# A change to a kernel

A Trainium2 kernel in raw Bass. Each change is traced through the code before it is run; then its result is given, and at the end why.

## The inputs

From the reference program:

~~~python
D_MODEL = 1024
BATCH = 1
SEQ = 1024
DEPTH = 1
DEC_BATCH = 8
DEC_SEQ = 1
PAST_LEN = 8192
PAGE_SIZE = 128
POOL_WIDTH = D_MODEL // 2
POOL_WINDOWS = (2, 4, 8, 16)
N_POOL_GROUPS = len(POOL_WINDOWS)
POOL_GROUP_DIM = POOL_WIDTH // N_POOL_GROUPS
POOL_STATE_LEN = max(POOL_WINDOWS) - 1
N_HEADS = 8
QK_NOPE_DIM = 64
QK_ROPE_DIM = 32
QK_HEAD_DIM = QK_NOPE_DIM + QK_ROPE_DIM
V_HEAD_DIM = 64
MLA_WIDTH = N_HEADS * V_HEAD_DIM
Q_LORA_RANK = 384
KV_LORA_RANK = 256
MIX_WIDTH = POOL_WIDTH + MLA_WIDTH
IN_WIDTH = POOL_WIDTH + Q_LORA_RANK + KV_LORA_RANK + QK_ROPE_DIM
D_FF = 2816
CONV_WIDTH = 3
CONV_STATE_LEN = CONV_WIDTH - 1
ROPE_BASE = 10000.0
RMS_EPS = 1e-6
Q_BLOCK = 128
kernel_name = "hymba_pool_mla_convffn_step"
~~~

The reference program's inputs, by name, type and shape:

~~~text
x_prompt: float32 [1, 1024, 1024]
x_sample: float32 [8, 1, 1024]
cache_ckv: float32 [1, 640, 128, 256]
cache_kpe: float32 [1, 640, 128, 32]
state_pool: float32 [1, 8, 15, 512]
state_conv: float32 [1, 8, 2, 2816]
page_table: int32 [8, 64]
g_mix: float32 [1, 1024]
w_in: float32 [1, 1024, 1184]
g_q_a: float32 [1, 384]
w_uq: float32 [1, 384, 768]
g_qn: float32 [1, 80]
g_kv_a: float32 [1, 256]
w_uk: float32 [1, 256, 8, 64]
g_kn: float32 [1, 80]
w_uv: float32 [1, 256, 8, 64]
w_pool: float32 [1, 4, 128, 128]
s_pool: float32 [1, 512]
g_out: float32 [1, 1024]
w_o: float32 [1, 1024, 1024]
g_ffn: float32 [1, 1024]
w_gate: float32 [1, 1024, 2816]
w_up: float32 [1, 1024, 2816]
conv_w: float32 [1, 3, 2816]
conv_b: float32 [1, 2816]
w_down: float32 [1, 2816, 1024]
~~~

## The kernel

This version passes the check below. Parts that the changes do not touch are left out, as marked.

~~~python
from contextlib import ExitStack
import math
import numpy as np
import concourse.bass as bass
from concourse import mybir
F32 = mybir.dt.float32
F32R = mybir.dt.float32r
I32 = mybir.dt.int32
ALU = mybir.AluOpType
ACT = mybir.ActivationFunctionType
AX = mybir.AxisListType
P = 128
D = 1024
DC = D // P
SEQ = 1024
NB = 8
PAST = 8192
# ... lines 18 to 20 left out
PT = NT - 1
PW = D // 2
WINDOWS = (2, 4, 8, 16)
HIST = max(WINDOWS) - 1
NH, DN, DR, DV = 8, 64, 32, 64
DH = DN + DR
HR = DR // 2
# ... lines 28 to 33 left out
EPS = 1e-6
SCALE = DH ** -0.5
ROPE_BASE = 10000.0
# ... lines 37 to 39 left out
def row_broadcast(ap, n):
    return bass.AP(ap.tensor, ap.offset, [[0, P], [1, n]])
# ... lines 42 to 55 left out
    def sb(self, name, shape, dt=F32, side="left"):
        return self.stack.enter_context(self.nc.sbuf_tensor(f"{self.tag}_{name}", shape, dt, side=side))
    def at(self, name, shape, dt, offset):
        return self.nc.alloc_sbuf_tensor_at(f"{self.tag}_{name}", shape, dt, offset=offset)
    def ps(self, name, shape, dt=F32):
        return self.stack.enter_context(self.nc.psum_tensor(f"{self.tag}_{name}", shape, dt))
    def sem(self, name):
        return SEMAPHORES.alloc(self.nc, f"{self.tag}_{name}")
POST = [(0, 1, 0) for _ in range(NT)]
class Steps:
    def __init__(self, eng, sem, base=None):
        self.eng, self.sem, self.n, self.base = eng, sem, 0, base
    def __call__(self, ins):
        self.n += 1
        ins.then_inc(self.sem, 1)
        self.wait(self.n)
    def mark(self, ins):
        self.n += 1
        ins.then_inc(self.sem, 1)
        return self.n
    def wait(self, n):
        self.eng.wait_ge(self.sem, n if self.base is None else self.base + n)
def newton_rsqrt(dve, step, out, mean, guess, tmp):
    step(dve.tensor_tensor(tmp, guess, guess, ALU.mult))
    step(dve.tensor_tensor(tmp, tmp, mean, ALU.mult))
    step(dve.tensor_scalar(tmp, tmp, -0.5, 1.5, ALU.mult, ALU.add))
    return dve.tensor_tensor(out, tmp, guess, ALU.mult)
# ... lines 83 to 104 left out
        rot = c.sb("rot", [P, 4, HR])
# ... lines 106 to 118 left out
        mean = keep.room[:, 5 * D + PW:6 * D].rearrange("p (g t) -> p g t", g=4)
# ... lines 120 to 124 left out
        keep.counts = c.at("counts", [P, 4, 16], F32, free_raw + 4480)
        averaged, counts_in = keep.averaged, keep.counts_in = c.sem("averaged"), c.sem("counts_in")
# ... lines 127 to 135 left out
        act_step, dve_step, pool_step = c.sem("act_step"), c.sem("dve_step"), c.sem("pool_step")
# ... lines 137 to 148 left out
        keep.projected, keep.u_out, keep.kpe_out, keep.state_kept = projected, u_out, kpe_out, state_kept
        keep.u_kept, keep.q_kept, keep.kv_kept, keep.w_kv_in = u_kept, q_kept, kv_kept, w_kv_in
        keep.q_turned, keep.kv_turned, keep.stored_kv = q_turned, kv_turned, stored_kv
        keep.roped, keep.w_lo_done, keep.pages_in = roped, w_lo_done, pages_in
# ... lines 153 to 514 left out
        self.nc, self.io, self.keep, self.T, self.out = nc, io, keep, tr, out
        self.w_uq = c.at("w_uq", [P, RQ // P, NH * DH], F32, keep.base)
        at, piece = keep.heads_at, 4 * DH
# ... lines 518 to 537 left out
        at = keep.spare_at
        lat_hi1 = c.at("lat_hi1", [P, 5, P], F32R, at)
        at += 4 * 5 * P
        self.ss = place("ss", [P, 2, NH])
        self.mean, self.log, self.guess, self.rs = (place(n, [P, 2 * NH]) for n in ("mean", "log", "guess", "rs"))
# ... lines 543 to 554 left out
        self.rot = spare[:, q_size:q_size + 4 * NH * HR].rearrange("p (n h d) -> p n h d", n=4, h=NH)
# ... lines 556 to 560 left out
        self.squared, self.summed, self.guessed = c.sem("squared"), c.sem("summed"), c.sem("guessed")
        self.q_scaled, self.k_ready, self.rotated = c.sem("q_scaled"), c.sem("k_ready"), c.sem("rotated")
        self.act_step, self.dve_step, self.pool_step = c.sem("act_step"), c.sem("dve_step"), c.sem("pool_step")
        self.gains = c.sem("gains")
        self.averaged, self.sample_d = keep.averaged, c.sem("sample_d")
        self.NCONST = 8
        keep.mask_in = c.sem("mask_in")
# ... lines 568 to 581 left out
        nc, io, keep, consts = self.nc, self.io, self.keep, self.consts
# ... lines 583 to 594 left out
        nc, keep, w_uk, w_uq = self.nc, self.keep, self.keep.w_uk, self.w_uq
# ... lines 596 to 638 left out
        nc, keep, T, number, units = self.nc, self.keep, self.T, self.number, self.units
# ... lines 640 to 691 left out
        nc, keep, G = self.nc, self.keep, 4 * DH
# ... lines 693 to 703 left out
        for sem in (self.keep.q_kept, self.keep.kv_kept):
# ... lines 705 to 711 left out
        nc, keep, T, number = self.nc, self.keep, self.T, self.number
        sq_q, sq_k, sq_e, kpe_ss, s_pool = self.sq_q, self.sq_k, self.sq_e, self.kpe_ss, self.s_pool
        step = Steps(act, self.act_step)
# ... lines 715 to 801 left out
        nc, keep = self.nc, self.keep
        sq_q, sq_k, kpe_ss, ss, mean, log, guess, rs = (self.sq_q, self.sq_k, self.kpe_ss, self.ss, self.mean, self.log,
                                                        self.guess, self.rs)
        g_row, q_nat, k_nat, s_sum = self.g_row, self.q_nat, self.k_nat, self.s_sum
        step = Steps(dve, self.dve_step)
# ... lines 807 to 882 left out
        nc, keep, q_nat, rot = self.nc, self.keep, self.q_nat, self.rot
        step = Steps(pool, self.pool_step)
# ... lines 885 to 899 left out
def attend_prompt(nc, io, keep):
    with ExitStack() as stack:
# ... lines 902 to 906 left out
        total = c.sb("total", [P, 2])
        inv = c.sb("inv", [P, 2])
        S = c.ps("S", [P, 2, SEQ])
        T = c.ps("T", [P, 2, 512])
        O = c.ps("O", [P, 2, 512])
        scored, masked, maxed, exped, normed = (c.sem(n) for n in ("scored", "masked", "maxed", "exped", "normed"))
# ... lines 913 to 916 left out
            c.sem("mirror_step"), c.sem("norm_guessed"), c.sem("arm_made"), c.sem("arm_guessed"), c.sem("mirror_made"))
# ... lines 918 to 927 stand in the diff
# ... lines 928 to 930 left out
        for n, (hp, i, e) in enumerate(items):
# ... lines 932 to 942 left out
        def _(sp):
            sp.dma_start(keep.mixed_dram[:, 0:4, :], keep.mixT[:, 0:4, :]).then_inc(keep.mixed_stored, 16)
            for hp in range(NH // 2):
                sp.wait_ge(out_kept, PT * (hp + 1))
                sp.dma_start(keep.mixed_dram[:, 4 + hp, 0:SEQ], keep.mixT[:, 4 + hp, 0:SEQ]).then_inc(keep.mixed_stored, 16)
        @block.gpsimd
        def _(pool):
            step = Steps(pool, mirror_step)
            first = keep.v_row[:, :, 0]
            gather(nc, io, keep, 0, (0,))
# ... lines 953 to 962 stand in the diff
            nc.gpsimd.tensor_tensor(keep.s_new[0:NB], mine, off, ALU.add)
            pool.wait_ge(norm_guessed, 1)
            step(newton_rsqrt(nc.gpsimd, step, stat[STEP], stat[SQUARE], stat[GUESS], stat[LOG]))
# ... lines 966 to 989 left out
            for ck in range(2):
                nc.gpsimd.tensor_tensor(keep.fresh[:, 0, ck, :].rearrange("p (h d) -> p h d", h=NH),
                                        keep.w_mirror.rearrange("p (h d) -> p h d", h=NH),
                                        keep.u[:, ck, 0, :].unsqueeze(2).to_broadcast([P, NH, DN]), ALU.mult)\
                  .then_inc(made_step, 1)
                pool.wait_ge(made_step, ck + 1)
                nc.gpsimd.tensor_tensor(keep.fresh[:, 0, ck, :], keep.fresh[:, 0, ck, :], keep.w_uk[:, ck, :], ALU.add)\
                  .then_inc(w_made, 1)
            for ck in range(2):
                pool.wait_ge(w_hi_set, ck + 1)
# ... lines 1000 to 1005 stand in the diff
# ... lines 1006 to 1014 left out
            def prepare(u):
# ... lines 1016 to 1018 left out
                if what == "w":
                    for j in range(4):
                        h, ck = divmod(4 * k + j, 2)
                        last = nc.tensor.transpose(t[0:DN, j * P:(j + 1) * P], keep.w_uk[:, ck, h * DN:(h + 1) * DN],
# ... lines 1023 to 1033 stand in the diff
                        for h in range(NH):
                            last = nc.tensor.matmul(t[:, (ck * NH + h) * NB:(ck * NH + h + 1) * NB], w_ukT[ck][:, h, :],
                                                    mirrorT[:, h, :], start=True, stop=True)
# ... lines 1037 to 1117 left out
        def _(act):
# ... lines 1119 to 1148 left out
            def keep_prepared(u):
# ... lines 1150 to 1152 left out
                if what == "w":
                    for ck in range(2):
# ... lines 1155 to 1165 stand in the diff
                last.then_inc(kept, 1)
            def split_w(ck):
                act.wait_ge(w_made, ck + 1)
                nc.scalar.activation(keep.w_hi[:, 0, ck, :], keep.fresh[:, 0, ck, :], ACT.Copy).then_inc(w_hi_set, 1)
# ... lines 1170 to 1186 left out
CHUNK = P * 8
CHUNKS = PAST // CHUNK
TILES = PAST // P
PAIRS = TILES // 2
WIDE = NH * DN
RING = CHUNKS * 3 // 2
RAWS = (TILES + 1) * NH
CELLS = RAWS + 2 * TILES * NH + TILES
EXTRA = 2 * D - CELLS
XS = 3
HALF_AT = tuple(n for n in range(19, PAIRS) if n != 28)
# ... lines 1198 to 1209 stand in the diff
            nc.gpsimd.indirect_dma_start(dst, None, rows, at).then_inc(keep.slot_in[s], 16)
def cache_and_merge(nc, io, keep):
    START, PACE = 36, 7
    with ExitStack() as stack:
        c = Ctx(nc, stack, "ca")
        slot_in = keep.slot_in
        lat, kpe = keep.lat, keep.kpe_ring
# ... lines 1217 to 1235 left out
        small = split + 8 * D
# ... lines 1237 to 1239 left out
        top_of = [small + 4 * EXTRA]
        def after(name, shape):
            n = 4 * int(np.prod(shape[1:]))
            top_of.append(top_of[-1] + (n + 31) // 32 * 32)
            return c.at(name, shape, F32, top_of[-2])
        cells = after("cells", [P, 2, CELLS])
# ... lines 1246 to 1256 stand in the diff
        peak = after("peak", [NH, 1])
# ... lines 1258 to 1268 stand in the diff
        eps, mix_mean, mix_log, mix_guess, r_mix, x_mean, x_log, x_guess, r_x1, ssx = (
# ... lines 1270 to 1275 left out
        TT, KP, CT = banks[:, 4:6, :], banks[:, 6, :], banks[:, 7, :]
        topT, spread = CT[0:NH, RK:RK + P], CT[:, RK + P:RK + P + NH]
        OUT, T = KS, TT
# ... lines 1279 to 1289 stand in the diff
        totalled = c.sem("totalled")
        top_turned, peaked, diag_set, top_spread = (c.sem("top_turned"), c.sem("peaked"), c.sem("diag_set"),
                                                    c.sem("top_spread"))
        complete, pool_step = c.sem("complete"), c.sem("pool_step")
        act_step, pe_summed = c.sem("act_step"), c.sem("pe_summed")
        kpe_squared = keep.kpe_squared = c.sem("kpe_squared")
        w_in, w_made, w_hi_set, w_step = (c.sem(n) for n in ("w_in", "w_made", "w_hi_set", "w_step"))
# ... lines 1297 to 1320 left out
        keep.half_done, keep.h_lo_done, keep.x1_half, keep.x1_stored = half_done, h_lo_done, x1_half, stored
        keep.tiles_stored = [16 * len(range(n, NT, XS)) for n in range(XS)]
# ... lines 1323 to 1326 left out
        def _(sp):
            def load_m(i):
# ... lines 1329 to 1339 stand in the diff
            sp.wait_ge(keep.mixed_stored, 16 * (1 + NH // 2))
            load_m(0)
            sp.wait_ge(probs_done, NB - 1)
            for j in range(2 * DC):
                k, g = divmod(j, 2)
                if j >= 2:
                    sp.wait_ge(w_o_lo_done, j - 1)
                sp.dma_start(w_raw[g][:], io["w_o"][0, k * P:(k + 1) * P, g * 512:(g + 1) * 512]).then_inc(w_o_in[g], 16)
            sp.wait_ge(summed, NB * TILES)
            sp.wait_ge(pe_summed, NB * CHUNKS)
            load_m(1)
            load_x(0)
            load_m(2)
            for i in range(1, XS):
# ... lines 1354 to 1356 left out
            sp.wait_ge(complete, NB)
# ... lines 1358 to 1380 left out
        PARTS = ((0, TILES * 3 // 4), (TILES * 3 // 4, TILES))
        def sequences(eng, body, last=None):
            for b in range(NB):
                body(b % 2, b, b // 2)
        @block.gpsimd
        def _(pool):
            def chunk_sums(i):
                n = width(i)
                pool.wait_ge(mix_squared, i + 1)
# ... lines 1390 to 1437 stand in the diff
        @block.tensor
        def _(pe):
            def chunk_in(par, r, n):
                pe.wait_ge(slot_in[par * CHUNKS + n], r * 32 + 32)
# ... lines 1442 to 1461 left out
            def keys(par, b, n):
                pe.wait_ge(lo_done, b * PAIRS + n + 1)
                for t in range(2):
                    if n >= 1 or b > 0:
                        pe.wait_ge(scored, b * TILES + 2 * n + t - 1)
                    terms = [(x, w, ck) for ck in range(2) for x, w in ((hi, w_hi), (hi, w_lo), (lo, w_hi))]
                    for m, (x, w, ck) in enumerate(terms):
# ... lines 1469 to 1487 stand in the diff
                    pe.wait_ge(ctx_out, b)
                for t in range(TILES + 1):
                    q = t % 4
                    v = lat[par][t // 8][:, (t % 8) * RK:(t % 8 + 1) * RK] if t < TILES else keep.ckv_s[:]
                    last = nc.tensor.matmul(CT[q * 32:q * 32 + NH, 0:RK], probs[:, t, :], v, start=(t < 4),
                                            stop=(t >= TILES - 3))
                last.then_inc(weighted, 1)
            def sequence(par, b, r):
                first, final = (b == n for n in (0, NB - 1))
# ... lines 1497 to 1506 stand in the diff
                        spread_top(b - 1)
                    if n == 18 and not first:
                        weigh(1 - par, b - 1)
                    if n + 1 < PAIRS:
                        turn(par, b, r, n + 1)
# ... lines 1512 to 1526 stand in the diff
            def project(i, a):
# ... lines 1528 to 1612 left out
        def _(act):
            def sequence(par, b, r):
                later = b > 0
                for n in range(PAIRS):
                    act.wait_ge(turned, b * PAIRS + n + 1)
                    if n >= 2 or later:
                        act.wait_ge(keyed, b * TILES + 2 * n - 2)
                    nc.scalar.activation(hi[:, n % 2], TT[:, n % 2, :].rearrange("p (t c k) -> p t c k", t=2, c=2),
                                         ACT.Copy).then_inc(hi_done, 1)
                    if n == 3 and later:
                        guess_norms(b - 1)
                    if n == 27 and b == NB - 1:
                        guess_norms(b, 0, *PARTS[0])
                    if n == 16 and later:
                        exp(1 - par, b - 1)
                    if n >= 1:
                        squares(par, b, n - 1)
# ... lines 1630 to 1636 stand in the diff
                        if n in HALF_AT:
                            split_w_o(HALF_AT.index(n))
                        if n == 25:
                            square_mixed(0)
                        if n == 26:
                            split_mixed(0)
# ... lines 1643 to 1676 left out
            def hidden_hi(i):
# ... lines 1678 to 1680 left out
                if i == PT:
                    act.wait_ge(h_turned, 2 * i + 1)
                    nc.scalar.activation(keep.h_hi[:, :, SEQ:TOK], T[:, 0, 0:DC * NB].rearrange("p (c t) -> p c t", t=NB),
                                         ACT.Copy).then_inc(h_hi_done, 1)
                    return
                for u in range(2):
                    act.wait_ge(h_turned, 2 * i + u + 1)
# ... lines 1688 to 1698 stand in the diff
                  .then_inc(kpe_squared, 1)
            def squares(par, b, n):
                for t in range(2):
                    act.wait_ge(keyed, b * TILES + 2 * n + t + 1)
                    if n >= 1 or b > 0:
                        act.wait_ge(summed, b * TILES + 2 * n + t - 1)
                    nc.scalar.activation(SQ[:, t, :], KK[:, t, :], ACT.Square).then_inc(squared, 1)
            def split_w(b, ck):
                act.wait_ge(w_made, 2 * (b - 1) + ck + 1)
# ... lines 1708 to 1714 stand in the diff
                act.wait_ge(shifted, b + 1)
                if b > 0:
                    act.wait_ge(weighted, b)
                nc.scalar.activation(probs[:], raw[:, par], ACT.Exp).then_inc(probs_done, 1)
# ... lines 1719 to 1748 left out
        def _(dve):
# ... lines 1750 to 1758 left out
            def refresh_sum(b, ck):
                dve.wait_ge(w_step, 2 * (b - 1) + ck + 1)
                nc.vector.tensor_tensor(fresh[:, b % 2, ck, :], fresh[:, b % 2, ck, :], keep.w_uk[:, ck, :], ALU.add)\
                  .then_inc(w_made, 1)
            def refresh_lo(b, ck):
                dve.wait_ge(w_hi_set, 2 * (b - 1) + ck + 1)
# ... lines 1765 to 1777 stand in the diff
                    dve.wait_ge(hi_done, b * PAIRS + n + 1)
                    if n >= 2 or later:
                        dve.wait_ge(keyed, b * TILES + 2 * n - 2)
                    nc.vector.tensor_tensor(lo[:, n % 2], TT[:, n % 2, :].rearrange("p (t c k) -> p t c k", t=2, c=2),
                                            hi[:, n % 2].bitcast(F32), ALU.subtract).then_inc(lo_done, 1)
                    if n == 0 and later:
                        sums(1 - par, b - 1, PAIRS - 1)
                    if n in FRESH_AT and b < NB - 1:
# ... lines 1786 to 1799 stand in the diff
                        if n in HALF_AT:
                            split_w_o(HALF_AT.index(n))
                        if n == 28:
                            split_mixed(0)
# ... lines 1804 to 1870 left out
            def sums(par, b, n, tiles=(0, 1)):
                for t in tiles:
                    dve.wait_ge(squared, b * TILES + 2 * n + t + 1)
                    nc.vector.tensor_tensor(raw[:, par, 2 * n + t, :], KK[:, t, :].rearrange("p (h d) -> p h d", d=DN)[:, :, 0],
# ... lines 1875 to 1885 stand in the diff
            def tail(par, b, n):
                if n == TOP_AT:
                    dve.wait_ge(complete, b + 1)
                    nc.vector.tensor_reduce(top[:], raw[:, par].rearrange("p t h -> p h t"), AX.X, ALU.max)\
                      .then_inc(maxed, 1)
                elif n == PEAK_AT:
                    dve.wait_ge(top_turned, b + 1)
                    nc.vector.tensor_reduce(peak[:], topT, AX.X, ALU.max).then_inc(peaked, 1)
                    dve.wait_ge(peaked, b + 1)
                    nc.vector.tensor_scalar(diag[:], keep.ident[0:NH, 0:NH], peak[:], None, ALU.mult)\
                      .then_inc(diag_set, 1)
                elif n == SPREAD_AT:
                    dve.wait_ge(top_spread, b + 1)
                    nc.vector.tensor_copy(top_all[:], spread).then_inc(reduced, 1)
                elif n == TOTAL_AT:
                    dve.wait_ge(probs_done, b + 1)
                    nc.vector.tensor_reduce(keep.total[:, bass.ds(b, 1), :].rearrange("p o h -> p (o h)"),
                                            probs[:].rearrange("p t h -> p h t"), AX.X, ALU.add)\
                      .then_inc(totalled, 1)
                elif n == CTX_AT:
                    dve.wait_ge(weighted, b + 1)
# ... lines 1907 to 1918 stand in the diff
            nc.vector.memset(eps[:], EPS).then_inc(eps_set, 1)
# ... lines 1920 to 1954 left out
        self.nc, self.io, self.keep = nc, io, keep
        at, newc_size = keep.after_uv, (4 * FC * (2 + NB) + 31) // 32 * 32
        self.free = at + newc_size + 4 * FC * TOK
        keep.newc = c.at("newc", [P, FC, 2 + NB], F32, at)
        keep.gT = c.at("gT", [P, FC, TOK], F32, at + newc_size)
# ... lines 1960 to 1970 left out
        self.raw = (keep.gate_raw, up_raw[:])
        self.w_hi, self.w_lo = (gate_hi[:], up_hi[:]), (gate_lo[:], up_lo[:])
        self.gate, self.acc, self.sig = room[:, 0, :], room[:, 1, 0:TOK], room[:, 2, 0:TOK]
        self.rows = keep.gT[0:20, FC - 3:FC, :].rearrange("p c t -> p (c t)")[:, 0:FF]
# ... lines 1975 to 1985 left out
        keep.down_in = [c.sem(f"down_in{n}") for n in range(2)]
        keep.mlp = self
# ... lines 1988 to 1996 left out
        io, keep, rows = self.io, self.keep, self.rows
# ... lines 1998 to 2001 left out
        for par in range(2):
# ... lines 2003 to 2009 left out
        nc, keep, GU = self.nc, self.keep, (self.G, self.U)
        def product(kind, js):
            for k in range(DC):
                for n, (w, h) in enumerate(((self.w_hi, keep.h_hi), (self.w_hi, keep.h_lo), (self.w_lo, keep.h_hi))):
                    for j in js:
                        ins = nc.tensor.matmul(GU[kind][:, j, :], w[kind][:, k, :], h[:, k, j * F3:(j + 1) * F3],
                                               start=(k == 0 and n == 0), stop=(k == DC - 1 and n == 2))
            return ins
# ... lines 2018 to 2043 left out
        nc, keep = self.nc, self.keep
# ... lines 2045 to 2047 left out
        for sem, n in zip(keep.x1_stored, keep.tiles_stored):
# ... lines 2049 to 2070 left out
        nc, keep = self.nc, self.keep
# ... lines 2072 to 2075 left out
        for sem, n in zip(keep.x1_stored, keep.tiles_stored):
# ... lines 2077 to 2127 left out
    RING = 6
# ... lines 2129 to 2131 left out
        self.nc, self.io, self.keep = nc, io, keep
# ... lines 2133 to 2137 left out
        self.raw = [keep.down_raw[:, 0, :], keep.down_raw[:, 1, :]] + [more[:, n, :] for n in range(self.RING - 2)]
# ... lines 2139 to 2169 left out
        RING = self.RING
# ... lines 2171 to 2180 left out
        io, keep, y, y_s, RUNS = self.io, self.keep, self.y, self.y_s, self.RUNS
# ... lines 2182 to 2217 left out
        nc, keep, mlp, RUNS, GROUP = self.nc, self.keep, self.keep.mlp, self.RUNS, self.GROUP
# ... lines 2219 to 2262 left out
        nc, keep = self.nc, self.keep
# ... lines 2264 to 2274 left out
        nc, keep = self.nc, self.keep
# ... lines 2276 to 2286 left out
        nc, keep = self.nc, self.keep
# ... lines 2288 to 2325 left out
def program(nc, io):
    with ExitStack() as stack:
        c = Ctx(nc, stack, "keep")
        keep = Keep()
        SEMAPHORES.taken = []
        keep.slot_in = [nc.alloc_semaphore(f"keep_slot_in{n}") for n in range(2 * CHUNKS)]
        keep.mixed_stored = nc.alloc_semaphore("keep_mixed_stored")
# ... lines 2333 to 2338 stand in the diff
        keep.sub_row = c.sb("sub_row", [P, 1])
        keep.fold = c.sb("fold", [P, NH])
        keep.own = c.sb("own", [NB, NB, NH])
        keep.g_out = c.sb("g_out", [P, DC])
        keep.total = c.sb("total", [P, NB, NH])
        keep.ctx = c.sb("ctx", [P, NB, RK])
        keep.q_s = keep.ctx[0:NB].rearrange("p b c -> p (b c)")[:, NH * DH:2 * NH * DH].rearrange("p (h d) -> p h d", h=NH)
        rows = keep.ctx[0:NB].rearrange("p b c -> p (b c)")
        keep.v_row = rows[:, 0:NH * DN].rearrange("p (h d) -> p h d", h=NH)
        keep.mirror = rows[:, NH * DN:NH * DN + 11 * NH].rearrange("p (n h) -> p n h", h=NH)
        keep.scratch = rows[:, NH * DN + 11 * NH:NH * DN + 11 * NH + 2 * NB * NH]
        keep.w_row = rows[:, 2 * NH * DH:2 * NH * DH + NH * DN].rearrange("p (h d) -> p h d", h=NH)
        keep.w_uv = c.sb("w_uv", [P, RK // P, NH * DV])
        keep.w_mirror = keep.w_uv[:, 1, :]
        keep.after_uv = nc.sbuf_base
        keep.gate_raw = keep.w_uv[:].rearrange("p c (a n) -> p (c a) n", n=P)
        keep.down_raw = keep.ctx[:].rearrange("p (t a) c -> p t (a c)", t=2)
        with ExitStack() as attention:
            c = Ctx(nc, attention, "attn")
            keep.w_uk = c.sb("w_uk", [P, RK // P, NH * DN])
            keep.s_own = c.sb("s_own", [NB, NH])
            keep.pages = c.sb("pages", [P, PAST // CHUNK * NB], I32)
# ... lines 2361 to 2367 stand in the diff
            keep.spare_end = nc.sbuf_base
# ... lines 2369 to 2373 left out
                keep.kpe = c.sb("kpe", [P, NT, DR])
# ... lines 2375 to 2422 left out
    inv = np.float32(ROPE_BASE) ** (-np.arange(0, DR, 2, dtype=np.float32) / np.float32(DR))
# ... lines 2424 to 2452 left out
~~~

## The check

Each version is built for the chip and then run in the instruction-level simulator with its race detector on. The run must end, and the outputs must be finite and agree with the reference within bounds. A version can fail by a data race, a semaphore race, a deadlock, NaN or inf, wrong values, a read of memory that it has not written, or a refusal by the build. The simulator fills memory that was never written with NaN and refuses most reads of bytes that still belong to an earlier tile.

## Change 1, to the kernel above

~~~diff
--- before.py
+++ after.py
@@ -918,10 +918,9 @@
         reflect_step, reflected = c.sem("reflect_step"), c.sem("reflected")
         row_stored, mirror_logged = c.sem("row_stored"), c.sem("mirror_logged")
         stat = [keep.mirror[:, n, :] for n in range(COEF + 1)]
-        row_in, made_step, w_made, w_hi_set, rep_done, ckv_zeroed, ckv_in = (
-            c.sem(n) for n in ("row_in", "made_step", "w_made", "w_hi_set", "rep_done", "ckv_zeroed", "ckv_in"))
+        row_in, made_step, w_made, w_hi_set, q_stored, ckv_zeroed, ckv_in = (
+            c.sem(n) for n in ("row_in", "made_step", "w_made", "w_hi_set", "q_stored", "ckv_zeroed", "ckv_in"))
         w_ukT = [c.at(f"w_ukT{n}", [DN, NH, P], F32, keep.dead + 4 * D + 8 * D * n) for n in range(2)]
-        rep = c.at("rep", [NB, NH, 4, DR], F32, keep.dead + 36 * D)
         mirrorT = c.at("mirrorT", [DN, NH, NB], F32, keep.dead + 40 * D)
         mine, off = (keep.scratch[:, n * NB * NH:(n + 1) * NB * NH].rearrange("p (b h) -> p b h", h=NH) for n in range(2))
         items = [(hp, i if hp % 2 else PT - 1 - i, e) for hp in range(NH // 2) for i in range(PT)
@@ -953,10 +952,8 @@
             nc.gpsimd.memset(keep.ckv_s[:], 0.0).then_inc(ckv_zeroed, 1)
             pool.wait_ge(ckv_zeroed, 1)
             pool.dma_start(keep.ckv_s[0:NB, :], io["new_ckv_sample"][0, :, 0, :]).then_inc(ckv_in, 16)
-            nc.gpsimd.memset(keep.q_pe[:], 0.0)
+            pool.dma_start(keep.q_dram.rearrange("b (h d) -> b h d", h=NH), keep.q_s[:, :, DN:DH]).then_inc(q_stored, 16)
             step(nc.gpsimd.memset(keep.s_new[:], MASKED))
-            nc.gpsimd.tensor_copy(rep[:], keep.q_s[:, :, DN:DH].unsqueeze(2).to_broadcast([NB, NH, 4, DR]))\
-              .then_inc(rep_done, 1)
             step(nc.gpsimd.tensor_scalar(off, keep.own[:], 1.0, -MASKED, ALU.subtract, ALU.mult))
             step(nc.gpsimd.tensor_tensor(mine, keep.own[:], keep.s_own[:].unsqueeze(1).to_broadcast([NB, NB, NH]),
                                          ALU.mult))
@@ -1000,6 +997,7 @@
                 nc.gpsimd.tensor_tensor(keep.w_lo[:, 0, ck, :], keep.fresh[:, 0, ck, :],
                                         keep.w_hi[:, 0, ck, :].bitcast(F32), ALU.subtract)
             pool.wait_ge(ckv_in, 16)
+            pool.wait_ge(q_stored, 16)
         @block.tensor
         def _(pe):
             def score(n):
@@ -1023,11 +1021,9 @@
                                                    keep.ident[:])
                 elif what == "q":
                     pe.wait_ge(arm_made, 1)
-                    pe.wait_ge(rep_done, 1)
                     for h in range(NH):
-                        nc.tensor.transpose(t[0:DN, h * NB:(h + 1) * NB], keep.v_row[:, h, :], keep.ident[0:NB, 0:NB])
-                        last = nc.tensor.transpose(t[:, (NH + h) * NB:(NH + h + 1) * NB],
-                                                   rep[:, h].rearrange("b s d -> b (s d)"), keep.ident[0:NB, 0:NB])
+                        last = nc.tensor.transpose(t[0:DN, h * NB:(h + 1) * NB], keep.v_row[:, h, :],
+                                                   keep.ident[0:NB, 0:NB])
                 else:
                     pe.wait_ge(kept, number["q", 0] + 1)
                     for ck in range(2):
@@ -1155,11 +1151,7 @@
                         last = nc.scalar.activation(w_ukT[ck][:, 2 * k:2 * k + 2, :],
                                                     t[0:DN].rearrange("p (a c k) -> p a c k", a=2, c=2)[:, :, ck, :], ACT.Copy)
                 elif what == "q":
-                    nc.scalar.activation(mirrorT[:].rearrange("p h b -> p (h b)"), t[0:DN, 0:NH * NB], ACT.Copy)
-                    for s in range(4):
-                        rows = slice(DR * s, DR * (s + 1))
-                        last = nc.scalar.activation(keep.q_pe[rows, :, s, :],
-                                                    t[rows, NH * NB:2 * NH * NB].rearrange("p (h b) -> p b h", h=NH), ACT.Copy)
+                    last = nc.scalar.activation(mirrorT[:].rearrange("p h b -> p (h b)"), t[0:DN, 0:NH * NB], ACT.Copy)
                 else:
                     last = nc.scalar.activation(keep.u[:], t[:, 0:2 * NH * NB].rearrange("p (c h b) -> p c b h", c=2, h=NH),
                                                 ACT.Copy)
@@ -1198,12 +1190,17 @@
 FRESH_AT, SUM_AT, HI_AT, LO_AT = (17, 20), (18, 21), (20, 23), (22, 25)
 FOLD_AT, HEADS_AT, TURN_AT = 3, 4, 6
 TOP_AT, PEAK_AT, SPREAD_AT, TOTAL_AT, CTX_AT = 9, 11, 13, 17, 21
+MEAN_AT, RAW_AT, NORM_AT, OWN_AT, SHIFT_AT = 1, 2, 4, 5, 13
+GATHER_AT = {20: (0, 1), 22: (2,), 23: (3,), 25: (4,), 27: (5,), 28: (6,), 30: (7,)}
+PRODUCT_LAG = 2
 def gather(nc, io, keep, b, chunks):
     par = b % 2
     for n in chunks:
         s = par * CHUNKS + n
         if b >= 1 and n >= RING - CHUNKS:
-            nc.gpsimd.wait_ge(keep.kpe_squared, (b - 1) * CHUNKS + n - (RING - CHUNKS) + 1)
+            freed = (b - 1) * CHUNKS + n - (RING - CHUNKS) + 1
+            nc.gpsimd.wait_ge(keep.kpe_squared, freed)
+            nc.gpsimd.wait_ge(keep.product_made, 4 * freed)
         at = bass.IndirectOffsetOnAxis(ap=keep.index[:, b * CHUNKS + n:b * CHUNKS + n + 1], axis=0)
         for dst, name in ((keep.kpe_ring[:, (b * CHUNKS + n) % RING, :], "cache_kpe"), (keep.lat[par][n], "cache_ckv")):
             rows = io[name][0].rearrange("n (s k) c -> (n s) (k c)", k=8)
@@ -1246,11 +1243,15 @@
         cut = [0, RAWS, RAWS + TILES * NH, RAWS + 2 * TILES * NH, CELLS]
         raw, rot, ss = (cells[:, :, cut[n]:cut[n + 1]].rearrange("p a (t h) -> p a t h", h=NH) for n in range(3))
         kss = cells[:, :, cut[3]:cut[4]]
-        kpeT = after("kpeT", [P, 2, P])
+        product_at = top_of[-1]
+        ctx_turned = after("ctx_turned", [P, 2, P])
+        merged = after("merged", [P, 2, P])
         squares_at = top_of[-1]
         kpe_sq = after("kpe_sq", [P, 8, DR])
-        q_pe = after("q_pe", [P, 2, P])
-        mean = after("mean", [P, TILES, NH])
+        head_rows = after("head_rows", [P, TILES, NH])
+        products = [c.at(f"product{n}", [P, 2 * NH, DR], F32, at) for n, at in enumerate((product_at, squares_at + 4 * 8 * DR))]
+        q_row = [c.at("q_row_even", [P, NH * DR], F32, small)[:], keep.q_row_odd[:]]
+        assert 4 * NH * DR <= 4 * EXTRA
         guess, tmp = (keep.w_uv[:, n, :].rearrange("p (t h) -> p t h", h=NH) for n in range(2))
         top = after("top", [P, NH])
         top_all = after("top_all", [P, NH])
@@ -1258,11 +1259,11 @@
         diag = after("diag", [NH, NH])
         assert top_of[-1] <= nc.sbuf_top
         g_ffn = keep.w_uk[:].rearrange("p c n -> p (c n)")
-        ctxT = kpeT[:].rearrange("p g k -> p (g k)")[:, 0:2 * NH * NB].rearrange("p (c h b) -> p c h b", c=2, h=NH)
-        out = mean[0:NB].rearrange("p t h -> p (t h)")
+        ctxT = ctx_turned[:].rearrange("p g k -> p (g k)")[:, 0:2 * NH * NB].rearrange("p (c h b) -> p c h b", c=2, h=NH)
+        out = head_rows[0:NB].rearrange("p t h -> p (t h)")
         spare = kpe_sq[:].rearrange("p k d -> p (k d)")
-        own = q_pe[0:NB].rearrange("p a n -> p (a n)")[:, 0:NB * NH].rearrange("p (b h) -> p b h", h=NH)
-        total, inv = (q_pe[0:NB].rearrange("p a n -> p (a n)")[:, (NB + n) * NH:(NB + n + 1) * NH] for n in range(2))
+        own = merged[0:NB].rearrange("p a n -> p (a n)")[:, 0:NB * NH].rearrange("p (b h) -> p b h", h=NH)
+        total, inv = (merged[0:NB].rearrange("p a n -> p (a n)")[:, (NB + n) * NH:(NB + n + 1) * NH] for n in range(2))
         m_s = spare[:, 0:DC * NB].rearrange("p (k t) -> p k t", k=DC)
         m_s_hi = c.at("m_s_hi", [P, DC, NB], F32R, squares_at + 4 * DC * NB)
         m_s_lo = c.at("m_s_lo", [P, DC, NB], F32R, squares_at + 8 * DC * NB)
@@ -1279,11 +1280,12 @@
         SS = KP[:, 0:2 * P].rearrange("p (a n) -> p a n", a=2)
         F = CT[:, NB * NH:NB * NH + P].rearrange("p (b c h) -> p b c h", b=NB, c=2)
         L, OT, O = CT[:, 0:NB * NH], CT[:, 0:4 * NB], CT[0:NB, :]
-        q_set, cleared = c.sem("q_set"), c.sem("cleared")
+        w_set = c.sem("w_set")
+        q_in = [c.sem(f"q_in{n}") for n in range(2)]
+        product_made = keep.product_made = c.sem("product_made")
+        product_read = c.sem("product_read")
         turned, hi_done, lo_done = c.sem("turned"), c.sem("hi_done"), c.sem("lo_done")
         keyed, squared, summed, scored = c.sem("keyed"), c.sem("squared"), c.sem("summed"), c.sem("scored")
-        pe_turned, pe_kept, pe_scored, pe_out = (c.sem("pe_turned"), c.sem("pe_kept"), c.sem("pe_scored"),
-                                                 c.sem("pe_out"))
         averaged, guessed, maxed, reduced = c.sem("averaged"), c.sem("guessed"), c.sem("maxed"), c.sem("reduced")
         shifted, probs_done, weighted, ctx_out = (c.sem("shifted"), c.sem("probs_done"), c.sem("weighted"),
                                                   c.sem("ctx_out"))
@@ -1329,11 +1331,18 @@
                 sp.dma_start(m[i % 3][:], keep.mixed_dram[:, :, i * P:(i + 1) * P]).then_inc(m_in[i % 3], 16)
             def load_x(i):
                 sp.dma_start(x[i % XS][:], x_rows[i]).then_inc(x_in[i % XS], 16)
+            def load_q(b):
+                sp.dma_start(q_row[b % 2], row_broadcast(keep.q_dram[b:b + 1, :], NH * DR)).then_inc(q_in[b % 2], 16)
+            load_q(0)
+            load_q(1)
             for b in range(1, NB):
                 if b >= 2:
                     sp.wait_ge(w_made, 2 * (b - 1))
                     sp.wait_ge(complete, b - 1)
                 sp.dma_start(w_row, row_broadcast(keep.w_dram[b:b + 1, :], WIDE)).then_inc(w_in, 16)
+                if b >= 2:
+                    sp.wait_ge(product_made, (b - 1) * PAIRS)
+                    load_q(b)
             sp.wait_ge(w_made, 2 * (NB - 1))
             sp.dma_start(g_ffn, row_broadcast(io["g_ffn"], D)).then_inc(g_ffn_in, 16)
             sp.wait_ge(pe_summed, (NB - 1) * CHUNKS)
@@ -1390,48 +1399,91 @@
                 step(nc.gpsimd.tensor_tensor(msq[:, :, 0:2, 0:n], msq[:, :, 0:2, 0:n], msq[:, :, 2:4, 0:n], ALU.add))
                 nc.gpsimd.tensor_tensor(msq[:, :, 0, 0:n], msq[:, :, 0, 0:n], msq[:, :, 1, 0:n], ALU.add)\
                   .then_inc(chunks_added, 1)
-            def tail(b):
-                par = b % 2
-                if b >= 1:
+            step = Steps(pool, pool_step)
+            def product(b, u):
+                par, k, made = b % 2, 2 * (u % 4), b * PAIRS + u
+                if u == 0:
+                    pool.wait_ge(q_in[par], 16 * (b // 2 + 1))
+                if u % 4 == 0:
+                    pool.wait_ge(slot_in[par * CHUNKS + u // 4], 32 * (b // 2 + 1))
+                if made >= 2:
+                    pool.wait_ge(product_read, made - 1)
+                keys = kpe[:, (b * CHUNKS + u // 4) % RING, k * DR:(k + 2) * DR].rearrange("p (k d) -> p k d", d=DR)
+                nc.gpsimd.tensor_tensor(products[u % 2][:].rearrange("p (k h) d -> p k h d", h=NH),
+                                        keys.unsqueeze(2).to_broadcast([P, 2, NH, DR]),
+                                        q_row[par].rearrange("p (h d) -> p h d", d=DR).unsqueeze(1)
+                                        .to_broadcast([P, 2, NH, DR]), ALU.mult).then_inc(product_made, 1)
+            def tail_mean(b, a=0, z=TILES):
+                mean = ss[:, b % 2, a:z]
+                if b >= 1 and a == 0:
                     pool.wait_ge(shifted, b)
-                for n, (a, z) in enumerate(PARTS if b == NB - 1 else ((0, TILES),)):
-                    if n == 1:
-                        chunk_sums(0)
-                    pool.wait_ge(summed, b * TILES + z)
-                    pool.wait_ge(pe_summed, b * CHUNKS + z // 8)
-                    step(nc.gpsimd.tensor_tensor(mean[:, a:z], ss[:, par, a:z], kss[:, par, a:z].unsqueeze(2)
-                                                 .to_broadcast([P, z - a, NH]), ALU.add))
-                    nc.gpsimd.tensor_scalar(mean[:, a:z], mean[:, a:z], 1.0 / DH, EPS, ALU.mult, ALU.add)\
-                      .then_inc(averaged, 1)
-                    pool.wait_ge(scored, b * TILES + z)
-                    pool.wait_ge(pe_out, b * CHUNKS + z // 8)
-                    step(nc.gpsimd.tensor_tensor(raw[:, par, a:z], raw[:, par, a:z], rot[:, par, a:z], ALU.add))
-                    pool.wait_ge(averaged, b + 1 + n)
-                    pool.wait_ge(guessed, b + 1 + n)
-                    step(newton_rsqrt(nc.gpsimd, step, guess[:, a:z], mean[:, a:z], guess[:, a:z], tmp[:, a:z]))
-                    step(nc.gpsimd.tensor_tensor(raw[:, par, a:z], raw[:, par, a:z], guess[:, a:z], ALU.mult))
-                nc.gpsimd.tensor_copy(raw[:, par, TILES, :], keep.s_new[:, b, :]).then_inc(complete, 1)
-                if b == NB - 1:
-                    chunk_sums(1)
+                pool.wait_ge(summed, b * TILES + z)
+                pool.wait_ge(pe_summed, b * CHUNKS + z // 8)
+                step(nc.gpsimd.tensor_tensor(mean, mean, kss[:, b % 2, a:z].unsqueeze(2)
+                                             .to_broadcast([P, z - a, NH]), ALU.add))
+                nc.gpsimd.tensor_scalar(mean, mean, 1.0 / DH, EPS, ALU.mult, ALU.add).then_inc(averaged, 1)
+            def tail_raw(b, a=0, z=TILES):
+                pool.wait_ge(scored, b * TILES + z)
+                pool.wait_ge(product_read, b * PAIRS + z // 2)
+                step(nc.gpsimd.tensor_tensor(raw[:, b % 2, a:z], raw[:, b % 2, a:z], rot[:, b % 2, a:z], ALU.add))
+            def tail_norm(b, part=0, a=0, z=TILES):
+                pool.wait_ge(averaged, b + 1 + part)
+                pool.wait_ge(guessed, b + 1 + part)
+                step(newton_rsqrt(nc.gpsimd, step, guess[:, a:z], ss[:, b % 2, a:z], guess[:, a:z], tmp[:, a:z]))
+            def tail_scale(b, a=0, z=TILES):
+                step(nc.gpsimd.tensor_tensor(raw[:, b % 2, a:z], raw[:, b % 2, a:z], guess[:, a:z], ALU.mult))
+            def tail_own(b):
+                nc.gpsimd.tensor_copy(raw[:, b % 2, TILES, :], keep.s_new[:, b, :]).then_inc(complete, 1)
+            def tail_shift(b):
                 pool.wait_ge(reduced, b + 1)
-                nc.gpsimd.tensor_tensor(raw[:, par], raw[:, par], top_all[:].unsqueeze(1)
+                nc.gpsimd.tensor_tensor(raw[:, b % 2], raw[:, b % 2], top_all[:].unsqueeze(1)
                                         .to_broadcast([P, TILES + 1, NH]), ALU.subtract).then_inc(shifted, 1)
-            step = Steps(pool, pool_step)
-            def paced(b):
-                for n in range(CHUNKS):
-                    pool.wait_ge(summed, (b - 1) * TILES + START + PACE * n // 2)
-                    gather(nc, io, keep, b, (n,))
+            def paced(b, n):
+                pool.wait_ge(summed, (b - 1) * TILES + START + PACE * n // 2)
+                gather(nc, io, keep, b, (n,))
+            def sequence(par, b, r):
+                for n in range(PAIRS):
+                    if b == 0 and n % 4 == 0 and 4 <= n < 4 * (CHUNKS - 2):
+                        pool.wait_ge(summed, 2 * n)
+                        gather(nc, io, keep, 0, (n // 4 + 2,))
+                    product(b, n)
+                    if b >= 1:
+                        if n == MEAN_AT:
+                            tail_mean(b - 1)
+                        if n == RAW_AT:
+                            tail_raw(b - 1)
+                        if n == NORM_AT:
+                            tail_norm(b - 1)
+                        if n == OWN_AT:
+                            tail_scale(b - 1)
+                            tail_own(b - 1)
+                        if n == SHIFT_AT:
+                            tail_shift(b - 1)
+                    if b + 1 < NB and n in GATHER_AT:
+                        if GATHER_AT[n][0] == 0:
+                            if b == 0:
+                                pool.wait_ge(keep.mixed_stored, 16 * (1 + NH // 2))
+                            else:
+                                pool.wait_ge(weighted, b)
+                        for k in GATHER_AT[n]:
+                            paced(b + 1, k)
+                    if b == NB - 1 and n == 26:
+                        tail_mean(b, *PARTS[0])
+                        tail_raw(b, *PARTS[0])
+                    if b == NB - 1 and n == 29:
+                        tail_norm(b, 0, *PARTS[0])
+                        tail_scale(b, *PARTS[0])
             gather(nc, io, keep, 0, (1, 2))
-            for n in range(3, CHUNKS):
-                pool.wait_ge(summed, TILES // CHUNKS * (n - 2))
-                gather(nc, io, keep, 0, (n,))
-            pool.wait_ge(keep.mixed_stored, 16 * (1 + NH // 2))
-            paced(1)
-            for b in range(NB):
-                tail(b)
-                if b + 2 < NB:
-                    pool.wait_ge(weighted, b + 1)
-                    paced(b + 2)
+            sequences(pool, sequence)
+            chunk_sums(0)
+            b = NB - 1
+            tail_mean(b, *PARTS[1])
+            tail_raw(b, *PARTS[1])
+            tail_norm(b, 1, *PARTS[1])
+            tail_scale(b, *PARTS[1])
+            tail_own(b)
+            chunk_sums(1)
+            tail_shift(b)
             for i in range(2, NT):
                 chunk_sums(i)
             down.gpsimd(pool)
@@ -1469,19 +1521,6 @@
                         last = nc.tensor.matmul(KK[:, t, :], x[:, n % 2, t, ck, :], w[:, par, ck, :],
                                                 start=(m == 0), stop=(m == 5))
                     last.then_inc(keyed, 1)
-            def turn_rotary(par, b, n):
-                if n >= 1 or b > 0:
-                    pe.wait_ge(pe_out, b * CHUNKS + n)
-                for g in range(2):
-                    last = nc.tensor.transpose(KP[:, g * P:(g + 1) * P],
-                                               kpe[:, (b * CHUNKS + n) % RING, g * P:(g + 1) * P], keep.ident[:])
-                last.then_inc(pe_turned, 1)
-            def rotary(par, b, n):
-                pe.wait_ge(pe_kept, b * CHUNKS + n + 1)
-                for g in range(2):
-                    last = nc.tensor.matmul(KP[:, (2 + g) * P:(3 + g) * P], kpeT[:, g, :], q_pe[:, par, :],
-                                            start=True, stop=True)
-                last.then_inc(pe_scored, 1)
             def weigh(par, b):
                 pe.wait_ge(probs_done, b + 1)
                 if b > 0:
@@ -1497,10 +1536,8 @@
                 if first:
                     turn(par, b, r, 0)
                 for n in range(PAIRS):
-                    if n == 0:
-                        pe.wait_ge(q_set, b + 1)
-                    if n % 4 == 0:
-                        turn_rotary(par, b, n // 4)
+                    if n == 0 and not first:
+                        pe.wait_ge(w_set, b)
                     if n == 11 and not first:
                         turn_top(b - 1)
                     if n == 13 and not first:
@@ -1512,15 +1549,11 @@
                     elif not final:
                         turn(1 - par, b + 1, r + par, 0)
                     keys(par, b, n)
-                    if n % 4 == 1:
-                        rotary(par, b, n // 4)
             def sum_squares(i):
                 n = width(i)
                 pe.wait_ge(chunks_added, i + 1)
                 if i >= 1:
                     pe.wait_ge(mix_averaged, i)
-                else:
-                    pe.wait_ge(pe_kept, NB * CHUNKS)
                 for a in range(2):
                     last = nc.tensor.matmul(SS[0:n, a, :], msq[:, a, 0, 0:n], keep.ones[:], start=True, stop=True)
                 last.then_inc(mix_summed, 1)
@@ -1630,7 +1663,7 @@
                     elif later:
                         squares(1 - par, b - 1, PAIRS - 1)
                     if n % 4 == 0:
-                        rotary_turned(par, b, n // 4)
+                        square_rotary(par, b, n // 4)
                     if b < NB - 1 and n in HI_AT:
                         split_w(b + 1, HI_AT.index(n))
                     if b == NB - 1:
@@ -1688,11 +1721,8 @@
                     nc.scalar.activation(keep.h_hi[:, 4 * u:4 * u + 4, i * P:i * P + n],
                                          T[:, u, :].rearrange("p (c t) -> p c t", t=P)[:, :, 0:n],
                                          ACT.Copy).then_inc(h_hi_done, 1)
-            def rotary_turned(par, b, n):
-                act.wait_ge(pe_turned, b * CHUNKS + n + 1)
-                if n >= 1 or b > 0:
-                    act.wait_ge(pe_scored, b * CHUNKS + n)
-                nc.scalar.activation(kpeT[:].rearrange("p g k -> p (g k)"), KP[:, 0:2 * P], ACT.Copy).then_inc(pe_kept, 1)
+            def square_rotary(par, b, n):
+                act.wait_ge(slot_in[par * CHUNKS + n], 32 * (b // 2 + 1))
                 if n >= 1 or b > 0:
                     act.wait_ge(pe_summed, b * CHUNKS + n)
                 nc.scalar.activation(kpe_sq[:].rearrange("p k d -> p (k d)"), kpe[:, (b * CHUNKS + n) % RING, :], ACT.Square)\
@@ -1708,7 +1738,7 @@
                 nc.scalar.activation(w_hi[:, b % 2, ck, :], fresh[:, b % 2, ck, :], ACT.Copy).then_inc(w_hi_set, 1)
             def guess_norms(b, part=0, a=0, z=TILES):
                 act.wait_ge(averaged, b + 1 + part)
-                nc.scalar.activation(tmp[:, a:z], mean[:, a:z], ACT.Ln).then_inc(act_step, 1)
+                nc.scalar.activation(tmp[:, a:z], ss[:, b % 2, a:z], ACT.Ln).then_inc(act_step, 1)
                 act.wait_ge(act_step, b + 1 + part)
                 nc.scalar.activation(guess[:, a:z], tmp[:, a:z], ACT.Exp, scale=-0.5).then_inc(guessed, 1)
             def exp(par, b):
@@ -1765,13 +1795,7 @@
                 last = nc.vector.tensor_tensor(w_lo[:, b % 2, ck, :], fresh[:, b % 2, ck, :],
                                                w_hi[:, b % 2, ck, :].bitcast(F32), ALU.subtract)
                 if ck == 1:
-                    last.then_inc(q_set, 1)
-            def queries(par, b):
-                if b > 1:
-                    dve.wait_ge(pe_scored, b * CHUNKS - CHUNKS)
-                return nc.vector.tensor_scalar(q_pe[:, par, 0:4 * NH],
-                                               keep.q_pe[:, bass.ds(b, 1)].rearrange("p o s h -> p (o s h)"),
-                                               1.0, None, ALU.mult)
+                    last.then_inc(w_set, 1)
             def sequence(par, b, r):
                 later = b > 0
                 for n in range(PAIRS):
@@ -1786,14 +1810,16 @@
                         refresh(b + 1, FRESH_AT.index(n))
                     if n in SUM_AT and b < NB - 1:
                         refresh_sum(b + 1, SUM_AT.index(n))
-                    if n == LO_AT[0] and b < NB - 1:
-                        queries(1 - par, b + 1)
                     if n in LO_AT and b < NB - 1:
                         refresh_lo(b + 1, LO_AT.index(n))
                     if n >= 1:
                         sums(par, b, n - 1)
+                    if n >= PRODUCT_LAG:
+                        rotary_scores(par, b, n - PRODUCT_LAG)
+                    elif later:
+                        rotary_scores(1 - par, b - 1, PAIRS - PRODUCT_LAG + n)
                     if n % 4 == 3:
-                        rotary_scores(par, b, n // 4)
+                        rotary_sums(par, b, n // 4)
                     if later:
                         tail(1 - par, b - 1, n)
                     if b == NB - 1:
@@ -1875,11 +1901,11 @@
                                             keep.coef[:, b, :], ALU.mult).then_inc(scored, 1)
                     nc.vector.tensor_reduce(ss[:, par, 2 * n + t, :], SQ[:, t, :].rearrange("p (h d) -> p h d", d=DN),
                                             AX.X, ALU.add).then_inc(summed, 1)
-            def rotary_scores(par, b, n):
-                dve.wait_ge(pe_scored, b * CHUNKS + n + 1)
-                nc.vector.tensor_copy(rot[:, par, 8 * n:8 * n + 8, :].rearrange("p (g s) h -> p g (s h)", g=2),
-                                      KP[:, 2 * P:4 * P].rearrange("p (g k) -> p g k", g=2)[:, :, 0:4 * NH])\
-                  .then_inc(pe_out, 1)
+            def rotary_scores(par, b, u):
+                dve.wait_ge(product_made, b * PAIRS + u + 1)
+                nc.vector.tensor_reduce(rot[:, par, 2 * u:2 * u + 2, :].rearrange("p t h -> p (t h)"), products[u % 2][:],
+                                        AX.X, ALU.add).then_inc(product_read, 1)
+            def rotary_sums(par, b, n):
                 dve.wait_ge(kpe_squared, b * CHUNKS + n + 1)
                 nc.vector.tensor_reduce(kss[:, par, 8 * n:8 * n + 8], kpe_sq[:], AX.X, ALU.add)\
                   .then_inc(pe_summed, 1)
@@ -1907,12 +1933,11 @@
                     nc.vector.tensor_scalar(keep.ctx[:, bass.ds(b, 1), :].rearrange("p o c -> p (o c)"), CT[:, 0:RK],
                                             1.0, None, ALU.mult).then_inc(ctx_out, 1)
             step = Steps(dve, dve_step)
-            nc.vector.memset(q_pe[:], 0.0).then_inc(cleared, 1)
             nc.vector.memset(CT[:], 0.0)
-            dve.wait_ge(cleared, 1)
-            queries(0, 0).then_inc(q_set, 1)
             sequences(dve, sequence)
             sums(1, NB - 1, PAIRS - 1)
+            for u in range(PAIRS - PRODUCT_LAG, PAIRS):
+                rotary_scores(1, NB - 1, u)
             for j in range(len(HALF_AT), 2 * DC):
                 split_w_o(j)
             steps = Steps(dve, add_step)
@@ -2333,6 +2358,7 @@
         keep.mixed_dram = nc.dram_tensor("mixed_scratch", (P, MIX // P, TOK), F32, kind="Internal").ap()
         keep.w_dram = nc.dram_tensor("mirror_scratch", (NB, NH * DN), F32, kind="Internal").ap()
         keep.coef_dram = nc.dram_tensor("coef_scratch", (NB, NH), F32, kind="Internal").ap()
+        keep.q_dram = nc.dram_tensor("rotary_scratch", (NB, NH * DR), F32, kind="Internal").ap()
         keep.x_dram = nc.dram_tensor("x_scratch", (NT, P, D), F32, kind="Internal").ap()
         keep.ident = c.sb("ident", [P, P])
         keep.ones = c.sb("ones", [P, P])
@@ -2361,7 +2387,7 @@
             keep.index = c.sb("index", [P, PAST // CHUNK * NB], I32)
             keep.spare_at = nc.sbuf_base
             keep.s_new = c.sb("s_new", [P, NB, NH])
-            keep.q_pe = c.sb("q_pe", [P, NB, 4, NH])
+            keep.q_row_odd = c.sb("q_row_odd", [P, NH * DR])
             keep.u = c.sb("u", [P, 2, NB, NH])
             keep.coef = c.sb("coef", [P, NB, NH])
             keep.ckv_s = c.sb("ckv_s", [P, RK])
~~~

### Trace

1. Hunks in order.
- 918/953/1000/1023/1155: `rep`, `rep_done` and the `q_pe` transposes go. A Pool DMA copies `keep.q_s[:, :, DN:DH]` to `keep.q_dram`, with `q_stored` awaited at 16.
- 1198: new schedule constants; `gather` also waits on `product_made`.
- 1246/1258: `kpeT`, `q_pe`, `mean` become `ctx_turned`, `merged`, `head_rows`; `products[0/1]` and `q_row[0/1]` are laid over storage.
- 1279: semaphores `w_set`, `q_in`, `product_made`, `product_read`; four `pe_*` ones go.
- 1329: SP gains `load_q`.
- 1390: Pool runs `product`, split tails and gathers in one sequence.
- 1469/1497/1512: PE loses the rotary work on `KP`.
- 1630/1688/1708: ACT `square_rotary`; norms read `ss`.
- 1765/1786/1875/1907: DVE reduces products in `rotary_scores(par, b, u)`; `rotary_sums` keeps `pe_summed`.
- 2333/2361: `q_dram`; `q_row_odd` replaces `keep.q_pe`.

2. Does the query path work? `q_s` occupies ctx columns 768 to 1535, clear of `v_row` (0:512), `mirror`, `scratch` (to 728) and `w_row` (1536 up). Pool waits `q_stored` 16 before its part of the block ends. SP then loads row b, broadcast over 128 partitions, as 256 floats. `load_q(b)` for b >= 2 waits `product_made, (b - 1) * PAIRS`: for b=2, 32, all products of sequence 0, the last user of `q_row[0]`. Pool waits `q_in[par]` at 16*(b//2+1). This closes on those two waits.

3. Sizes. `products` are 16*32*4 = 2048 bytes. Product 0 covers `ctx_turned` plus `merged` (1024 + 1024); product 1 starts after `kpe_sq` (1024) and covers `head_rows` (64*8*4 = 2048). The even row takes 1024 bytes of 4*EXTRA: CELLS = 520+1024+64 = 1608, EXTRA = 440, so 1760 bytes. `q_row_odd` is 1024 bytes, as was `q_pe` (8*4*8*4). Other users of the `small` region are left out.

4. Are the operands legal? The product is [P,2,8,32] with zero-step broadcasts, SBUF only, on Pool; DVE reduces [P,16,32] into [P,16]. Pool touches no PSUM. The engine rules close this.

5. Is the product ring safe? For made = 0 and 1 no wait is needed; for made = 2, `product_read >= 1`; for made = 222 (b=6, u=30), `product_read >= 221`; for made = 223, `product_read >= 222`. Each buffer is overwritten only after its previous reduce. DVE waits `product_made >= b*32+u+1`. Closed.

6. Can the in-order Pool stream deadlock? At b>=1, n=2, `tail_raw(b-1)` wants `product_read >= b*32`, met by DVE step 1 (u = 31 of b-1), whose product was issued earlier. `tail_norm` at n=4 wants `guessed` b, from ACT n=3, which needs `averaged` from Pool n=1. `complete` comes at n=5, before DVE step 9. `tail_shift` at n=13 wants `reduced`, from DVE step 13, which has consumed only u = 11, already issued. `weighted >= b` at n=20 comes from PE n=18, after ACT n=16, after the shift.

7. The paced gathers: n=20 wants up to `summed` b*64+39 (DVE step 20). n=28 wants +57, pair 28, DVE step 29. Before that, step 28 needs only product 26, and the sums of step 29 precede its `rotary_scores` of u=27. n=30 wants +60, step 30. In sequence 0, n=4 wants 8 (pair 3, step 4). No cycle. The last sequence's part-0 tail at n=26 wants `product_read` 7*32+24, at DVE step 25. Closed.

8. Does in-place `ss` lose data? DVE next writes `ss[:, par]` two sequences on; it waits `complete, b + 1` in `tail` at step 9 in between, after all Pool reads of `ss`, `rot` and `kss`. Closed.

9. PE removals: `sum_squares(0)` drops its `pe_kept` wait because no rotary transpose now writes `KP`. For b=0 the dropped `q_set` wait leaves weights from the earlier block. `w_set` reaches b before sequence b reads them. Closed.

10. Who else frees `kpe_ring`? `product` is a new reader: `keys = kpe[:, (b * CHUNKS + u // 4) % RING, ...]`. With RING = 12 and slots of 8*32*4 = 1024 bytes, `gather` got `product_made, 4 * freed`. For gather(7, n=7): freed = 6*8+7-4+1 = 52, products 208, exactly chunk 51 finished in slot 3. That side closes.

11. What does SP write after sequence 6? `sp.wait_ge(pe_summed, (NB - 1) * CHUNKS)`, then `mixed_stored`, then `load_m(0)`, a DMA into `m[0]`, [128, 8, 128] floats, 4096 bytes per partition. The declaration of `m` is left out. Three `m` buffers are 12288 bytes, exactly 12 ring slots. The load must land early, since `square_mixed(0)` runs at n=25 of sequence 7. Sequence 7 occupies chunks 56 to 63, slots 8..11 and 0..3, so slots 4..7 (chunks 52..55) are the four that `pe_summed >= 56` frees: 4096 bytes. The latent tiles of b=6 are not freed by that semaphore; they need `weighted` 7. The printed wait therefore points to `m[0]` over slots 4..7.

12. Does `pe_summed >= 56` still cover all ring readers of b=6? Formerly `rotary_scores` waited `pe_scored` before the kss reduce that raised `pe_summed`, so the transposes were finished. Now at DVE n=31 of b=6: `rotary_scores(par, b, 29)`, then `rotary_sums(par, b, 7)` raises `pe_summed` to 56. Only products through u=29 are known complete. Products u=30 and u=31 both read chunk 55, slot 55 % 12 = 7. Product 31 may start only after `product_read` 222, which the u=29 reduce raises just before that `rotary_sums`.

13. Does another SP wait order it? The last `product_made` wait in the loop is b=7: 6*32 = 192, sequence 5's end. `complete, b - 1` there is 6, and `w_made` 14 comes from DVE step 21 of b=6. `mixed_stored` is older still. `probs_done, NB - 1`, which would imply the `product_read` wait of 224 in `tail_raw(6)`, comes after `load_m(0)`. Nothing orders the reads by products 30 and 31 before that DMA write. The Trainium skill's DMA page says any semaphore wait happens on the issuing sequencer before dispatch, so no later wait helps.

14. At the end `load_m(1)` and `load_m(2)` wait `summed` 512 and `pe_summed` 64, while products 30 and 31 of b=7 read chunk 63, slot 3. `sums(1, NB - 1, 31)` precedes the last two `rotary_scores` calls. Before those loads SP has also waited `w_o_lo_done` 14, which DVE raises in `split_w_o(13)` after these two calls and their `product_made` waits of 255 and 256, so these reads are ordered.

15. Forecast: steps 2 to 9 close. The fault is the ring reuse by `load_m(0)`: Pool reads of slot 7 in sequence 6 are not ordered with the SP DMA write, whatever the timing. It rests on `m[0]` lying in the ring, which its wait and size indicate though its line is left out. A data race is expected first.

Verdict before the run: it fails with a data race (chance of passing: 24 in 100).

### Result

The version failed with a data race.

~~~text
RaceCondition: Single-core race (core 0)
WRITE(ca_m0_5479) without proper synchronization with prior op READ(cache_kpe_3182) which is Pool instruction #650, but this WRITE is only synchronized with Pool instructions through #649. The current op is SDMA packets on HWDGE queue of SP (qSPDynamicHW) engines 0,1,2,3,4,5,6,7,8,9,10,11,12,13,14,15 (#75 on engine 0).
Prior Instruction I-6980 :  PL TensorTensor wait:S[ca_product_read]>=221 out=[dt.float32@ca_product0_5499_set:[[512, 128], [1, 512]]] in=[dt.float32@cache_kpe_3182_set+1920:[[3072, 128], [32, 2], [0, 8], [1, 32]], dt.float32@ca_q_row_even_5501_set:[[256, 128], [0, 2], [1, 256]]] op=AluOpType.mult  update:S[ca_product_made]++1
Current Instruction I-5568 :  SP DMACopy wait:S[keep_mixed_stored]>=80 out=[dt.float32@ca_m0_5479_set:[[1024, 128], [128, 8], [1, 128]]] in=[dt.float32@mixed_scratch_set:[[1032, 1024], [1, 1], [1, 128]]] queue=qSPDynamicHW mode=Copy oob_is_err=True cce_op=AluOpType.bypass single_packet=False ant_dge_precooked=False  update:S[ca_m_in0]+=16
~~~

## Trying a fix

Steps 11 to 13 found it: Pool #650, waiting `product_read` 221, is product 222 (b=6, u=30); 1920 = 7*256 + 128 is slot 7, under `ca_m0`. SP lacks `product_made` 224. The patch also waits for 256 before `load_m(1)`.

~~~diff
--- before.py
+++ after.py
@@ -1347,4 +1347,5 @@
             sp.dma_start(g_ffn, row_broadcast(io["g_ffn"], D)).then_inc(g_ffn_in, 16)
             sp.wait_ge(pe_summed, (NB - 1) * CHUNKS)
+            sp.wait_ge(product_made, (NB - 1) * PAIRS)
             sp.wait_ge(keep.mixed_stored, 16 * (1 + NH // 2))
             load_m(0)
@@ -1357,4 +1358,5 @@
             sp.wait_ge(summed, NB * TILES)
             sp.wait_ge(pe_summed, NB * CHUNKS)
+            sp.wait_ge(product_made, NB * PAIRS)
             load_m(1)
             load_x(0)
~~~

Count 224 completes product 31 of sequence 6 before `m[0]` is written; 256 covers the last reads before `load_m(1)`. Neither product waits for the load it frees, so no cycle arises, and SP already waits on this semaphore. The remaining risk is a second fault hidden behind the first, chiefly in left-out users of `small` or of the product buffers after sequence 7. Chance of passing: 82 in 100.

The patched version passed the check.

The run confirms that the race is gone and no other fault shows in the simulator; the patched version was not run on a chip. The patch cures the fault. `load_m(0)` gives up any overlap with products 30 and 31 of sequence 6. The 256 wait is not needed: before `load_m(1)` SP has waited `w_o_lo_done` 14, which DVE raises after its `product_made` waits of 255 and 256; no run tested the 256 wait alone.

## Why change 1 failed

The deciding rule is that a write over bytes must be ordered after each earlier read of them; between Pool's reads and a DMA that SP issues, that takes a wait which implies that the reads have completed. It shows in the code, where `gather` waits for both ring readers, `kpe_squared` and `product_made`. Before the change, `dve.wait_ge(pe_scored, ...)` stood ahead of the reduce that raises `pe_summed`, and so carried the transposes' ring reads into it. On a chip the hazard is real (not run): SP's DMA is dispatched once its wait passes, and the Trainium skill's architecture page says that the engines run in parallel unless synchronised, so keys of chunk 55 may be replaced mid-read.

The trace in hindsight. The forecast was right. Step 12 decided it, by counting what `pe_summed` 56 covers, and step 13 ruled out the other SP waits. Step 11 placed `m[0]` over slots 4..7 by its size and wait, because its declaration is left out; the message confirms an overlap with the pair-30 read and the 1024 floats per partition of `m[0]`, and does not print where it starts. Step 14's loads are no second race: before `load_m(1)` SP has waited `w_o_lo_done` 14, which DVE raises after its `product_made` waits of 255 and 256, so those reads are ordered wherever the buffers lie. The deadlock arguments of steps 6 and 7 fit the passing run.

To carry over. When a ring gets a new reader or loses an old one, check every later writer of those bytes, including an unrelated buffer laid over the ring, and recount what its old wait still implies. Patching the ring's own refill (`gather` here) covers only one of those writers.
